# A change to a kernel

A Trainium2 kernel in Tile for eight cores. Each change is traced through the code before it is run; then its result is given, and at the end why.

## The inputs

From the reference program:

~~~python
D_MODEL = 2048
BATCH = 1
SEQ = 256
DEPTH = 2
HEAD_DIM = 128
N_HEADS = D_MODEL // HEAD_DIM
MIX_WIDTH = N_HEADS * HEAD_DIM
N_SB_HEADS = N_HEADS // 2
N_FOX_HEADS = N_HEADS - N_SB_HEADS
SB_WIDTH = N_SB_HEADS * HEAD_DIM
FOX_WIDTH = N_FOX_HEADS * HEAD_DIM
P_IN = 3 * SB_WIDTH + 4 * FOX_WIDTH + N_FOX_HEADS
D_FF = (11 * D_MODEL) // 4
N_EXPERTS = 8
TOP_K = 2
D_FF_EXPERT = D_MODEL // 2
BLOCK_Q = 128
N_QUERY_CHUNKS = 8
NORM_EPS = 1e-6
kernel_name = "hybrid_stickbreak_fox_moe_trunk"
_drawn_inputs = setup_float32
def setup_float32(seed: int = 0) -> dict:
    key = jax.random.key(0)
    ks = jax.random.split(key, 20)
    n_dense = (DEPTH + 1) // 2
    n_moe = DEPTH // 2
    nrm = jax.random.normal
    f32 = jnp.float32
    def gain(k, shape):
        return 1.0 + 0.02 * nrm(k, shape, f32)
    return {
        "x": nrm(ks[0], (BATCH, SEQ, D_MODEL), f32),
        "attn_norm": gain(ks[1], (DEPTH, D_MODEL)),
        "w_in": nrm(ks[2], (DEPTH, D_MODEL, P_IN), f32) * D_MODEL ** -0.5,
        "b_forget": 0.1 * nrm(ks[3], (DEPTH, N_FOX_HEADS), f32),
        "fox_q_norm": gain(ks[4], (DEPTH, HEAD_DIM)),
        "fox_k_norm": gain(ks[5], (DEPTH, HEAD_DIM)),
        "sb_out_norm": gain(ks[6], (DEPTH, SB_WIDTH)),
        "fox_out_norm": gain(ks[7], (DEPTH, FOX_WIDTH)),
        "w_out": nrm(ks[8], (DEPTH, MIX_WIDTH, D_MODEL), f32) * MIX_WIDTH ** -0.5,
        "ffn_norm": gain(ks[9], (DEPTH, D_MODEL)),
        "dense_w_gate": nrm(ks[10], (n_dense, D_MODEL, D_FF), f32) * D_MODEL ** -0.5,
        "dense_w_up": nrm(ks[11], (n_dense, D_MODEL, D_FF), f32) * D_MODEL ** -0.5,
        "dense_w_down": nrm(ks[12], (n_dense, D_FF, D_MODEL), f32) * D_FF ** -0.5,
        "router_w": nrm(ks[13], (n_moe, D_MODEL, N_EXPERTS), f32) * D_MODEL ** -0.5,
        "moe_w_gate": nrm(ks[14], (n_moe, N_EXPERTS, D_MODEL, D_FF_EXPERT), f32) * D_MODEL ** -0.5,
        "moe_w_up": nrm(ks[15], (n_moe, N_EXPERTS, D_MODEL, D_FF_EXPERT), f32) * D_MODEL ** -0.5,
        "moe_w_down": nrm(ks[16], (n_moe, N_EXPERTS, D_FF_EXPERT, D_MODEL), f32) * D_FF_EXPERT ** -0.5,
        "final_norm": gain(ks[17], (D_MODEL,)),
    }
def setup_float32(seed=0):
    import zlib
    import numpy as np
    out = dict(_drawn_inputs(seed))
    spreads = {}
    factors = {'fox_q_norm': 7.249, 'fox_k_norm': 4.584, 'fox_out_norm': 2.913, 'final_norm': 2.826}
    for name, (base, spread) in spreads.items():
        noise = np.random.default_rng([zlib.crc32(name.encode()), seed]).standard_normal(out[name].shape)
        drawn = base * np.exp(spread * noise) if base else spread * noise
        out[name] = __import__('jax').numpy.asarray(drawn.astype(out[name].dtype))
    for name, factor in factors.items():
        out[name] = (out[name] * factor).astype(out[name].dtype)
    return out
def setup_inputs():
    return {k: jnp.asarray(v).astype(jnp.bfloat16) for k, v in setup_float32(0).items()}
~~~

## The kernel

This version passes the check below.

~~~python
import concourse.tile as tile
import concourse.bass as bass
from concourse import mybir
BF = mybir.dt.bfloat16
HF = mybir.dt.float16
F32 = mybir.dt.float32
ALU = mybir.AluOpType
ACT = mybir.ActivationFunctionType
AX = mybir.AxisListType
A8 = ("core_a", "core_b", "hbm")
GROUPS = [list(range(8))]
P = 128
EPS = 1e-6
SCALE = 128 ** -0.5
NEG = -30000.0
NX = 11
CAP = 64
def input_shard_spec():
    return {
        "attn_norm": (None, A8),
        "ffn_norm": (None, A8),
        "final_norm": (A8,),
        "sb_out_norm": (None, A8),
        "fox_out_norm": (None, A8),
        "b_forget": (None, A8),
        "w_out": (None, None, A8),
        "dense_w_gate": (None, None, A8),
        "dense_w_up": (None, None, A8),
        "dense_w_down": (None, A8, None),
        "router_w": (None, A8, None),
        "moe_w_gate": (None, A8, None, None),
        "moe_w_up": (None, A8, None, None),
        "moe_w_down": (None, A8, None, None),
    }
def kernel(tc, ins, outs):
    nc = tc.nc
    out = outs[0]
    pid = nc.sync.partition_id()
    pidv = nc.vector.partition_id()
    pidp = nc.tensor.partition_id()
    slot_to = [(8 + j - pidv) % 8 for j in range(7)]
    slot_of = [y + (pidv + (y + 1)) // 8 for y in range(7)]
    from contextlib import ExitStack
    with ExitStack() as st:
        wp = st.enter_context(tc.sbuf_pool(name="wp", bufs=1))
        cp = st.enter_context(tc.sbuf_pool(name="cp", bufs=1))
        ap_ = st.enter_context(tc.sbuf_pool(name="ap", bufs=2))
        mp = st.enter_context(tc.psum_pool(name="mp", bufs=1))
        xn = cp.tile([P, 2, 256], BF, name="xn")
        gr0 = cp.tile([4, P], BF, name="gr0")
        gr = cp.tile([14, P], BF, name="gr")
        wf = cp.tile([P, 3, 2, 8], BF, name="wf")
        bfr = cp.tile([1, 2], BF, name="bfr")
        with nc.allow_non_contiguous_dma(reason="small"):
            nc.sync.dma_start(out=xn[:], in_=ins["x"][0, :, bass.ds(pid * 256, 256)].rearrange("(b p) c -> p b c", p=P))
            nc.scalar.dma_start(out=gr0[:], in_=ins["attn_norm"].rearrange("l (j p) -> (l j) p", p=P))
            for l in range(2):
                nc.sync.dma_start(out=wf[:, l], in_=ins["w_in"][l, bass.ds(pid * 256, 256), 7168:7176].rearrange("(j p) e -> p j e", p=P))
        nc.scalar.preload_act_table_set("natural_log_exp_and_others")
        def late_loads():
            with nc.allow_non_contiguous_dma(reason="small"):
                nc.sync.dma_start(out=gr[0:4, :], in_=ins["ffn_norm"].rearrange("l (j p) -> (l j) p", p=P))
                nc.sync.dma_start(out=gr[4:6, :], in_=ins["final_norm"].rearrange("(j p) -> j p", p=P))
                nc.sync.dma_start(out=gr[6:8, :], in_=ins["sb_out_norm"][:, :])
                nc.sync.dma_start(out=gr[8:10, :], in_=ins["fox_out_norm"][:, :])
                nc.sync.dma_start(out=gr[10:12, :], in_=ins["fox_q_norm"][:, :])
                nc.sync.dma_start(out=gr[12:14, :], in_=ins["fox_k_norm"][:, :])
                nc.sync.dma_start(out=wf[:, 2], in_=ins["router_w"][0].rearrange("(j p) e -> p j e", p=P))
                nc.sync.dma_start(out=bfr[:], in_=ins["b_forget"].rearrange("l o -> o l"))
        hist = []
        clock = [4.0]
        w_at = {}
        def wdma(key, cost, o, i):
            d = nc.sync.dma_start(out=o, in_=i)
            clock[0] += cost
            w_at.setdefault(key, []).append(clock[0])
            if len(hist) >= 2:
                tc.add_manual_dep(d.ins, hist[-2].ins.name, mybir.DependencyInfo(mybir.DependencyClass.Sync, mybir.DependencyReason.DATA), reason="throttle")
            hist.append(d)
        win = {}
        wout = {}
        def load_attn(l, tag):
            w = wp.tile([P, 16, 896], BF, name=f"win{l}", tag=tag)
            win[l] = w
            src = ins["w_in"][l].rearrange("(t p) c -> p t c", p=P)
            for k in range(8):
                if l == 0 and k == 2:
                    late_loads()
                wdma(f"in{l}", 1.5, w[:, 2 * k:2 * k + 2, :], src[:, 2 * k:2 * k + 2, bass.ds(pid * 896, 896)])
            wo = wp.tile([P, 8, 2, 256], BF, name=f"wout{l}", tag=f"wout{l}")
            wout[l] = wo
            for j in range(2):
                wdma(f"out{l}", 1.9, wo[:, :, j, :], ins["w_out"][l, j * 1024:(j + 1) * 1024, :].rearrange("(r p) c -> p r c", p=P))
        def split(key, o, i, n):
            step = 16 // n
            for k in range(n):
                wdma(key, 2.88e6 / n / 290e3, o[:, k * step:(k + 1) * step], i[:, k * step:(k + 1) * step])
        load_attn(0, "a")
        wg0 = wp.tile([P, 16, 704], BF, name="wg0", tag="c")
        split("dg", wg0[:], ins["dense_w_gate"][0].rearrange("(t p) c -> p t c", p=P), 8)
        wu0 = wp.tile([P, 16, 704], BF, name="wu0", tag="d")
        split("du", wu0[:], ins["dense_w_up"][0].rearrange("(t p) c -> p t c", p=P), 8)
        wd0 = wp.tile([P, 6, 2048], BF, name="wd0", tag="e")
        for t in range(5):
            wdma("dd", 1.8, wd0[:, t], ins["dense_w_down"][0, t * P:(t + 1) * P, :])
        wdma("dd", 0.9, wd0[0:64, 5], ins["dense_w_down"][0, 640:704, :])
        load_attn(1, "f")
        ua = wp.tile([P, 7, 2, 1024], BF, name="ua", tag="a")
        ub = wp.tile([P, 2, 2, 1024], BF, name="ub", tag="wout0")
        uc = wp.tile([P, 5, 2, 1024], BF, name="uc", tag="c")
        ud = wp.tile([P, 5, 2, 1024], BF, name="ud", tag="d")
        ue = wp.tile([P, 6, 2048], BF, name="ue", tag="e")
        gsrc = ins["moe_w_gate"][0, 0].rearrange("(u t p) c -> p u t c", p=P, t=2)
        usrc = ins["moe_w_up"][0, 0].rearrange("(u t p) c -> p u t c", p=P, t=2)
        gu_ = [ua[:, k] for k in range(7)] + [ub[:, 0]]
        uu_ = [uc[:, k] for k in range(5)] + [ud[:, k] for k in range(3)]
        du_ = [ud[:, 3 + k].rearrange("p t c -> p (t c)") for k in range(2)] + [ue[:, k] for k in range(6)]
        for k in range(8):
            wdma("mg", 1.8, gu_[k], gsrc[:, k])
        for q in range(2):
            for k in range(8):
                wdma(f"mu{q}", 0.9, uu_[k][:, :, q * 512:(q + 1) * 512], usrc[:, k, :, q * 512:(q + 1) * 512])
        for k in range(8):
            wdma("md", 1.8, du_[k], ins["moe_w_down"][0, 0, k * P:(k + 1) * P, :])
        g = nc.gpsimd
        ident = cp.tile([P, P], F32, name="ident")
        g.memset(ident[:], 0.0)
        g.affine_select(out=ident[:], in_=ident[:], compare_op=ALU.not_equal, fill=1.0, base=0, pattern=[[-1, P]], channel_multiplier=1)
        identb = cp.tile([P, P], BF, name="identb")
        nc.vector.tensor_copy(identb[:], ident[:])
        identh = cp.tile([P, P], HF, name="identh")
        nc.vector.tensor_copy(identh[:], ident[:])
        ones = cp.tile([P, P], F32, name="ones")
        nc.vector.memset(ones[:], 1.0)
        nones = cp.tile([P, P], HF, name="nones")
        nc.vector.memset(nones[:], -1.0)
        onesb = cp.tile([P, P], BF, name="onesb")
        nc.vector.memset(onesb[:], 1.0)
        ntri = cp.tile([P, P], HF, name="ntri")
        g.affine_select(out=ntri[:], in_=nones[:], compare_op=ALU.is_ge, fill=0.0, base=0, pattern=[[-1, P]], channel_multiplier=1)
        onesh = cp.tile([P, P], HF, name="onesh")
        nc.vector.memset(onesh[:], 1.0)
        triu = cp.tile([P, P], HF, name="triu")
        g.affine_select(out=triu[:], in_=onesh[:], compare_op=ALU.is_ge, fill=0.0, base=0, pattern=[[1, P]], channel_multiplier=-1)
        epsd = cp.tile([P, P], F32, name="epsd")
        nc.vector.tensor_scalar_mul(epsd[:], ident[:], 128 * EPS)
        zb = cp.tile([P, P], BF, name="zb")
        nc.vector.memset(zb[:], 0.0)
        nms = cp.tile([P, P], BF, name="nms")
        g.affine_select(out=nms[:], in_=zb[:], compare_op=ALU.is_gt, fill=NEG, base=0, pattern=[[1, P]], channel_multiplier=-1)
        nmf = cp.tile([P, P], BF, name="nmf")
        g.affine_select(out=nmf[:], in_=zb[:], compare_op=ALU.is_ge, fill=NEG, base=0, pattern=[[-1, P]], channel_multiplier=1)
        hids = [cp.tile([P, 8, P], HF, name=f"hid{b}") for b in range(2)]
        for b in range(2):
            g.memset(hids[b][64:128, 5, :], 0.0)
        g.memset(wd0[64:128, 5], 0.0)
        epst = cp.tile([P, 1], F32, name="epst")
        nc.vector.memset(epst[:], EPS)
        def ps(b, tag="mm", dt=F32):
            return mp.tile([P, 512 if dt == F32 else 1024], dt, name=f"ps_{tag}{b}", tag=f"{tag}{b}", bufs=2 if tag == "mm" else 1)
        def sb(shape, dt, name, tag=None, bufs=1):
            return ap_.tile(list(shape), dt, name=name, tag=tag or name, bufs=bufs)
        def w1(name, b, n=256):
            return sb([P, n], F32, f"{name}{b}", "w1", 10)
        def h5(name, b, dt=HF, n=256):
            return sb([P, n], dt, f"{name}{b}", "h5", 14)
        def big(name, b, shape, dt):
            return sb(shape, dt, f"{name}{b}", f"big{b}", 1)
        gn = cp.tile([P, 18], F32, name="gn")
        gqs = cp.tile([P, 2], F32, name="gqs")
        wfg = cp.tile([P, 3, 2, 8], F32, name="wfg")
        bff = cp.tile([1, 2], F32, name="bff")
        bfo = cp.tile([P, 2], F32, name="bfo")
        def fold(i):
            for j in range(2):
                gi = (0, 2, 6)[i] + j
                nc.vector.tensor_scalar_mul(wfg[:, i, j, :], wf[:, i, j, :], gn[:, gi:gi + 1])
        def early_prep():
            gps = ps(0, "sm", BF)
            nc.tensor.transpose(gps[:, 0:4], gr0[:], identb[0:4, 0:4])
            nc.vector.tensor_copy(gn[:, 0:4], gps[:, 0:4])
        def late_prep():
            gps = ps(0, "sm", BF)
            nc.tensor.transpose(gps[:, 0:14], gr[:], identb[0:14, 0:14])
            nc.vector.tensor_copy(gn[:, 4:18], gps[:, 0:14])
            nc.vector.tensor_scalar_mul(gqs[:], gn[:, 14:16], SCALE)
            fold(1)
            fold(2)
            nc.vector.tensor_copy(bff[:], bfr[:])
            bps = ps(1, "sm")
            nc.tensor.matmul(bps[:, 0:2], ones[0:1, :], bff[:], start=True, stop=True)
            nc.vector.tensor_copy(bfo[:], bps[:, 0:2])
        msgs = [cp.tile([P, 140], F32, name=f"msg{b}") for b in range(2)]
        for b in range(2):
            nc.vector.memset(msgs[b][:, 128:140], 0.0)
        iota1 = cp.tile([P, P], F32, name="iota1")
        g.iota(iota1[:], pattern=[[1, P]], base=1, channel_multiplier=0, allow_small_or_imprecise_dtypes=True)
        hfin = [cp.tile([P, 2, P], F32, name=f"hfin{b}") for b in range(2)]
        hres = [cp.tile([P, 2, P], F32, name=f"hres{b}") for b in range(2)]
        flat = lambda t: t.rearrange("p j t -> p (j t)")
        def rsqrt(o, i, scale):
            nc.scalar.activation(o, i, ACT.Ln, bias=epst[:], scale=scale)
            nc.scalar.activation(o, o, ACT.Exp, scale=-0.5)
        MM = 0.066
        AGT = 3.2
        rbuf = [[cp.tile([P, 8, 140], F32, name=f"rb{b}{k}") for k in range(2)] for b in range(2)]
        cc = st.enter_context(tc.collective(replica_groups=GROUPS, shared_outs=[r[:] for rr in rbuf for r in rr], sems=NX * 2))
        turn = [0, 0]
        def exchange(b, mine, n, dt, **kw):
            k = turn[b]
            turn[b] += 1
            full = rbuf[b][k % 2]
            view = full[:].rearrange("p r f -> p (r f)")
            view = (view if dt == F32 else view.bitcast(HF))[:, 0:8 * n].rearrange("p (r f) -> p r f", r=8)
            sem = cc.sems[b * NX + k]
            i = cc.remote_dma_broadcast_einops(view, mine, remote_sem=sem, **kw)
            cc.wait_inc(sem, i, acquire=[view])
            return view
        def allgather(b, mine, n, nm):
            return exchange(b, mine, n, mine.dtype, repeat="R p f -> S p R f")
        def row_stats(b, h, wi):
            sq = w1("sq", b)
            nc.scalar.activation(sq[:], flat(h[:]), ACT.Square)
            sps = ps(b, "sm")
            nm = 1
            if wi is not None:
                nm = 9
                for j in range(2):
                    nc.tensor.matmul(sps[:, 1:9], h[:, j, :], wfg[:, wi, j, :], start=(j == 0), stop=(j == 1))
            for j in range(2):
                nc.tensor.matmul(sps[:, 0:1], sq[:, j * P:(j + 1) * P], ones[:, 0:1], start=(j == 0), stop=(j == 1))
            return sps, nm
        def send_norm(b, gi, wi):
            m = msgs[b]
            msg = m[:, 0:128].bitcast(HF)
            nc.vector.tensor_scalar_mul(msg[:, 0:P], hres[b][:, 0, :], gn[:, gi:gi + 1])
            nc.vector.tensor_scalar_mul(msg[:, P:2 * P], hres[b][:, 1, :], gn[:, gi + 1:gi + 2])
            sps, nm = row_stats(b, hres[b], wi)
            nc.vector.tensor_copy(m[:, 128:128 + nm], sps[:, 0:nm])
            return allgather(b, m[:], 140, "rcv")
        def send_nat(b, h, gi, wi):
            hg = h5("fhg", b)
            for j in range(2):
                nc.vector.tensor_scalar_mul(hg[:, j * P:(j + 1) * P], h[:, j, :], gn[:, gi + j:gi + j + 1])
            m = msgs[b]
            tps = ps(b, "at", HF)
            for j in range(2):
                nc.tensor.transpose(tps[:, j * P:(j + 1) * P], hg[:, j * P:(j + 1) * P], identh[:])
            sps, nm = row_stats(b, h, wi)
            nc.vector.tensor_copy(m[:, 0:128].bitcast(HF)[:, 0:256], tps[:, 0:256])
            nc.vector.tensor_copy(m[:, 128:128 + nm], sps[:, 0:nm])
            return allgather(b, m[:], 140, "rcv")
        def stats(b, rcv, n=9):
            s = sb([P, 12], F32, f"st{b}")
            nc.vector.tensor_reduce(out=s[:, 0:n], in_=rcv[:, :, 128:128 + n].rearrange("p r e -> p e r"), op=ALU.add, axis=AX.X)
            rstd = sb([P, 1], F32, f"rstd{b}")
            rsqrt(rstd[:], s[:, 0:1], 1.0 / 2048)
            return s, rstd
        def bcast(b, col, nm):
            dg = h5("dg", b, F32, P)
            nc.vector.tensor_scalar_mul(dg[:], ident[:], col)
            bp = ps(b, "sm")
            nc.tensor.matmul(bp[:, 0:P], ones[:], dg[:], start=True, stop=True)
            R = sb([P, P], F32, f"{nm}{b}")
            nc.scalar.copy(R[:], bp[:, 0:P])
            return R
        def ktiles(rcv):
            rb = rcv[:, :, 0:128].bitcast(HF)
            return lambda t: rb[:, t // 2, (t % 2) * P:(t % 2 + 1) * P]
        def attention(l, b, rcv, cache):
            w = win[l]
            kt = ktiles(rcv)
            arr = w_at[f"in{l}"]
            acc = [ps(b), ps(b)]
            def mm(j, t, first):
                nc.tensor.matmul(acc[j // 4][:, (j % 4) * P:(j % 4 + 1) * P], w[:, t, j * P:(j + 1) * P], kt(t), start=first, stop=(t == 15), skip_group_check=True)
            s = None
            snd = big("snd", b, [P, 8, P], F32)
            nc.vector.memset(snd[:], 0.0)
            if l == 0:
                for t in range(16):
                    yield ("at", arr[t // 2])
                    for j in range(7):
                        mm(j, t, t == 0 and j % 4 == 0)
                    if t == 0:
                        s, rstd = stats(b, rcv)
                    yield ("pe", 7 * MM)
            else:
                for j in range(7):
                    yield ("at", arr[7])
                    for t in range(16):
                        mm(j, t, t == 0 and j % 4 == 0)
                    if j == 0:
                        s, rstd = stats(b, rcv)
                    yield ("pe", 16 * MM)
            for j in range(7):
                nc.vector.tensor_copy(snd[:, bass.ds(slot_to[j], 1), :].rearrange("p s t -> p (s t)"), acc[j // 4][:, (j % 4) * P:(j % 4 + 1) * P])
            rec = exchange(b, snd[:], P, F32, rearrange="R p S f -> S p R f")
            R = bcast(b, rstd[:], "R")
            if l == 0 and b == 0:
                late_prep()
            f4 = sb([P, 4], F32, f"f4{b}")
            nc.vector.scalar_tensor_tensor(f4[:, 0:1], s[:, bass.ds(pidv + 1, 1)], rstd[:], bfo[:, l:l + 1], ALU.mult, ALU.add)
            nc.vector.tensor_scalar(f4[:, 2:3], f4[:, 0:1], -1.0, 0.0, ALU.mult, ALU.max)
            nc.vector.scalar_tensor_tensor(f4[:, 1:2], f4[:, 2:3], 2.0, f4[:, 0:1], ALU.mult, ALU.add)
            nc.scalar.activation(f4[:, 1:2], f4[:, 1:2], ACT.Exp, scale=-1.0)
            nc.scalar.activation(f4[:, 1:2], f4[:, 1:2], ACT.Ln, bias=1.0)
            nc.vector.tensor_add(f4[:, 3:4], f4[:, 1:2], f4[:, 2:3])
            nlf = sb([P, P], HF, f"nlf{b}")
            nc.vector.tensor_scalar_mul(nlf[:], ones[:], f4[:, 3:4])
            yield ("pe", 0.3)
            yield ("lat", 1.6 + AGT, 0)
            part = lambda y: rec[:, bass.ds(slot_of[y], 1), :].rearrange("p s t -> p (s t)")
            kv = sb([P, 512], F32, f"kv{b}")
            sbqk = kv[:, 0:128].bitcast(HF).rearrange("p (a t) -> p a t", a=2)
            nc.vector.scalar_tensor_tensor(sbqk[:, 0, :], part(0), SCALE, R[:], ALU.mult, ALU.mult)
            nc.vector.tensor_mul(sbqk[:, 1, :], part(1), R[:])
            fqf = w1("fqf", b)
            nc.vector.tensor_mul(fqf[:, 0:P], part(3), R[:])
            nc.vector.tensor_mul(fqf[:, P:256], part(4), R[:])
            fsq = w1("fsq", b)
            nc.scalar.activation(fsq[:], fqf[:], ACT.Square)
            vT = h5("vT", b)
            nc.vector.tensor_mul(vT[:, 0:P], part(2), R[:])
            nc.vector.tensor_mul(vT[:, P:256], part(5), R[:])
            sg = sb([P, P], F32, f"sg{b}")
            nc.vector.tensor_mul(sg[:], part(6), R[:])
            while 0 not in cache and b == 1:
                yield ("pe", 0)
            cache[b, "k"] = sbqk
            n = b + 1
            z = ps(b, "at")
            for kb in range(n):
                o = z[:, kb * P:(kb + 1) * P]
                nc.tensor.matmul(o, cache[kb, "k"][:, 1, :], sbqk[:, 0, :], start=(kb == 0), stop=(kb != b), skip_group_check=True)
                if kb == b:
                    nc.tensor.matmul(o, identb[:], nms[:], start=False, stop=True, skip_group_check=True)
            az = w1("az", b)
            nc.scalar.activation(az[:, 0:n * P], z[:, 0:n * P], ACT.Abs)
            nc.scalar.activation(az[:, 0:n * P], az[:, 0:n * P], ACT.Exp, scale=-1.0)
            nc.scalar.activation(az[:, 0:n * P], az[:, 0:n * P], ACT.Ln, bias=1.0)
            sp = h5("sp", b)
            nc.vector.scalar_tensor_tensor(sp[:, 0:n * P], z[:, 0:n * P], 0.0, az[:, 0:n * P], ALU.max, ALU.add)
            yield ("pe", 3 * MM, 0)
            yield ("lat", 0.5, 0)
            fps = ps(b, "sm")
            nc.tensor.matmul(fps[:, 0:256], ones[:], fsq[:], start=True, stop=True)
            rq = w1("rq", b)
            rsqrt(rq[:], fps[:, 0:256], 1.0 / 128)
            fxqk = kv[:, 128:384].rearrange("p (a t) -> p a t", a=2)
            nc.vector.scalar_tensor_tensor(fxqk[:, 0, :], fqf[:, 0:P], gqs[:, l:l + 1], rq[:, 0:P], ALU.mult, ALU.mult)
            nc.vector.scalar_tensor_tensor(fxqk[:, 1, :], fqf[:, P:2 * P], gn[:, 16 + l:17 + l], rq[:, P:2 * P], ALU.mult, ALU.mult)
            yield ("pe", 8 * MM, 0)
            vps = ps(b, "sm", HF)
            for h in range(2):
                nc.tensor.transpose(vps[:, h * P:(h + 1) * P], vT[:, h * P:(h + 1) * P], identh[:])
            v = kv[:, 384:512].bitcast(HF)
            nc.vector.tensor_copy(v[:], vps[:, 0:256])
            yield ("pe", 2 * MM, 0)
            yield ("lat", 0.5, 0)
            for kb in range(n):
                for jb in range(kb, n):
                    nc.tensor.matmul(z[:, kb * P:(kb + 1) * P], (ntri if jb == kb else nones)[:], sp[:, jb * P:(jb + 1) * P], start=False, stop=(jb == n - 1), skip_group_check=True)
            wT = h5("wT", b)
            nc.scalar.activation(wT[:, 0:n * P], z[:, 0:n * P], ACT.Exp)
            cache[b, "f"] = fxqk
            cache[b, "v"] = v
            cache[b, "n"] = nlf
            cache[b] = True
            L = ps(b)
            for kb in range(n):
                o = L[:, kb * P:(kb + 1) * P]
                nc.tensor.matmul(o, fxqk[:, 0, :], cache[kb, "f"][:, 1, :], start=True, stop=False)
                if kb == b:
                    nc.tensor.matmul(o, identb[:], nmf[:], start=False, stop=False)
                for jb in range(kb + 1):
                    nc.tensor.matmul(o, cache[jb, "n"][:], (triu if jb == kb else onesh)[:], start=False, stop=(jb == kb))
            sm = sb([P, 4], F32, f"sm{b}")
            nc.vector.tensor_reduce(out=sm[:, 0:1], in_=L[:, 0:n * P], op=ALU.max, axis=AX.X, negate=True)
            pb = h5("pb", b)
            nc.scalar.activation(pb[:, 0:n * P], L[:, 0:n * P], ACT.Exp, bias=sm[:, 0:1], accum_out=sm[:, 1:2])
            nc.vector.tensor_scalar(sm[:, 2:3], sm[:, 1:2], sm[:, 1:2], 128 * EPS, ALU.mult, ALU.mult)
            ds = h5("ds", b, F32, P)
            nc.vector.tensor_scalar_mul(ds[:], ident[:], sm[:, 2:3])
            nc.scalar.activation(sg[:], sg[:], ACT.Exp, scale=-1.0)
            nc.vector.tensor_scalar_min(sg[:], sg[:], 1e18)
            nc.scalar.activation(sg[:], sg[:], ACT.Ln, bias=1.0)
            nc.scalar.activation(sg[:], sg[:], ACT.Exp, scale=-1.0)
            oT = ps(b, "at")
            for kb in range(n):
                nc.tensor.matmul(oT[:, 0:P], cache[kb, "v"][:, 0:P], wT[:, kb * P:(kb + 1) * P], start=(kb == 0), stop=(kb == n - 1))
            osq = h5("osq", b, BF)
            yield ("pe", 28 * MM, 0)
            yield ("lat", 1.1, 0)
            pt = ps(b, "sm", HF)
            for kb in range(n):
                nc.tensor.transpose(pt[:, kb * P:(kb + 1) * P], pb[:, kb * P:(kb + 1) * P], identh[:])
            pT = h5("pT", b)
            nc.vector.tensor_copy(pT[:, 0:n * P], pt[:, 0:n * P])
            yield ("pe", 2 * MM, 0)
            yield ("lat", 0.5, 0)
            for kb in range(n):
                nc.tensor.matmul(oT[:, P:2 * P], cache[kb, "v"][:, P:2 * P], pT[:, kb * P:(kb + 1) * P], start=(kb == 0), stop=(kb == n - 1))
            nc.scalar.activation(osq[:], oT[:, 0:256], ACT.Square)
            yield ("pe", 2 * MM, 0)
            yield ("lat", 0.6, 0)
            oss = ps(b, "sm")
            nc.tensor.matmul(oss[:, 0:P], onesb[:], osq[:, 0:P], start=True, stop=False)
            nc.tensor.matmul(oss[:, 0:P], ones[:], epsd[:], start=False, stop=True)
            nc.tensor.matmul(oss[:, P:256], ones[:], ds[:], start=True, stop=False)
            nc.tensor.matmul(oss[:, P:256], onesb[:], osq[:, P:256], start=False, stop=True)
            ors = w1("ors", b)
            nc.scalar.activation(ors[:], oss[:, 0:256], ACT.Ln, scale=1.0 / 128)
            nc.scalar.activation(ors[:], ors[:], ACT.Exp, scale=-0.5)
            om = h5("om", b)
            nc.vector.tensor_mul(sg[:], sg[:], ors[:, P:256])
            nc.vector.scalar_tensor_tensor(om[:, 0:P], oT[:, 0:P], gn[:, 10 + l:11 + l], ors[:, 0:P], ALU.mult, ALU.mult)
            nc.vector.scalar_tensor_tensor(om[:, P:256], oT[:, P:256], gn[:, 12 + l:13 + l], sg[:], ALU.mult, ALU.mult)
            orcv = allgather(b, om[:], 256, "orcv")
            yield ("pe", 10 * MM)
            yield ("lat", 1.2 + AGT)
            yield ("at", w_at[f"out{l}"][0])
            w = wout[l]
            hp = ps(b)
            for c in range(2):
                for t in range(16):
                    nc.tensor.matmul(hp[:, c * P:(c + 1) * P], w[:, t // 2, t % 2, c * P:(c + 1) * P], orcv[:, t // 2, (t % 2) * P:(t % 2 + 1) * P], start=(t == 0), stop=(t == 15))
                yield ("pe", 16 * MM)
            yield ("lat", 0.4, 0)
            hf = flat(hres[b][:])
            nc.vector.tensor_add(hf, hp[:, 0:256], hf)
        def act_group(b, gu, R, Ru, hid, nt, parts=P):
            m = parts
            N = nt * P
            f = lambda t: t.rearrange("p (a t) -> p a t", t=P)
            br = lambda r: r[0:m, :].unsqueeze(1).to_broadcast([m, nt, P])
            x = w1("gx", b)[0:m, 0:N]
            u = w1("gu", b)[0:m, 0:N]
            e = w1("ge", b)[0:m, 0:N]
            nc.vector.tensor_mul(f(x), f(gu[0:m, 0:N]), br(R))
            nc.scalar.activation(e, x, ACT.Exp, scale=-1.0)
            nc.vector.tensor_mul(f(u), f(gu[0:m, N:2 * N]), br(Ru))
            nc.vector.tensor_scalar_min(e, e, 1e18)
            nc.scalar.activation(e, e, ACT.Ln, bias=1.0)
            nc.scalar.activation(e, e, ACT.Exp, scale=-1.0)
            nc.vector.tensor_mul(u, u, x)
            nc.vector.tensor_mul(hid, u, e)
        def ffn_down(b, hid, kt, w, arr):
            ym = big("ym", b, [P, 8, 256], HF)
            for q in range(4):
                yield ("at", arr)
                yp = ps(b)
                for c in range(4):
                    ct = q * 4 + c
                    for t in range(kt):
                        nc.tensor.matmul(yp[:, c * P:(c + 1) * P], w[t][:, ct * P:(ct + 1) * P], hid[:, t, :], start=(t == 0), stop=(t == kt - 1))
                    if c == 3:
                        dst = ym[:, 2 * q:2 * q + 2, :].rearrange("p s c -> p (s c)")
                        if q % 2 == 0:
                            nc.scalar.copy(dst, yp[:])
                        else:
                            nc.vector.tensor_copy(dst, yp[:])
                    if c % 2 == 1:
                        yield ("pe", 2 * kt * MM)
            yield from reduce_partials(b, ym, hres[b])
        def reduce_partials(b, ym, dst):
            yr = exchange(b, ym[:], 256, HF, rearrange="R p S f -> S p R f")
            yield ("lat", 0.5 + AGT, 0)
            sp_ = ps(b, "sm")
            for r in range(8):
                nc.tensor.matmul(sp_[:, 0:256], identh[:], yr[:, r, :], start=(r == 0), stop=(r == 7))
            nc.vector.tensor_add(flat(dst[:]), sp_[:, 0:256], flat(hres[b][:]))
            yield ("pe", 16 * MM, 0)
            yield ("lat", 0.5, 0)
        def dense(b, rcv):
            kt = ktiles(rcv)
            hid = hids[b]
            R = None
            for q in range(3):
                gu = ps(b)
                n = 2 if q < 2 else 1
                for i, wv in enumerate((wg0, wu0)):
                    yield ("at", w_at["du"][-1] if i else w_at["dg"][-1])
                    for c in range(n):
                        m = 2 * q + c
                        for t in range(16):
                            nc.tensor.matmul(gu[:, (i * n + c) * P:(i * n + c + 1) * P], wv[:, t, m * P:(m + 1) * P], kt(t), start=(t == 0), stop=(t == 15))
                        if R is None:
                            s, rstd = stats(b, rcv, 1)
                        yield ("pe", 16 * MM)
                    if R is None:
                        R = bcast(b, rstd[:], "R")
                if q == 2:
                    for i, wv in enumerate((wg0, wu0)):
                        for t in range(16):
                            nc.tensor.matmul(gu[0:64, (2 + i) * P:(3 + i) * P], wv[:, t, 640:704], kt(t), start=(t == 0), stop=(t == 15))
                        yield ("pe", 16 * MM)
                act_group(b, gu, R[:], R[:], flat(hid[:, 2 * q:2 * q + n, :]), n)
                if q == 2:
                    act_group(b, gu[:, 256:512], R[:], R[:], hid[0:64, 5, :], 1, 64)
            yield ("lat", 1.7)
            yield from ffn_down(b, hid, 6, [wd0[:, t] for t in range(6)], w_at["dd"][5])
        def moe(b, rcv):
            mt = rcv[:, :, 0:128].bitcast(HF)
            s, rstd = stats(b, rcv)
            lg = sb([P, 8], F32, f"lg{b}")
            nc.vector.tensor_scalar_mul(lg[:], s[:, 1:9], rstd[:])
            m8 = sb([P, 8], F32, f"m8{b}")
            nc.vector.max(m8[:], lg[:])
            sel = sb([P, 8], HF, f"sel{b}")
            nc.vector.tensor_scalar(sel[:], lg[:], m8[:, 1:2], None, ALU.is_ge)
            cps = ps(b, "sm")
            nc.tensor.matmul(cps[:, 0:1], triu[:], sel[:, bass.ds(pidp, 1)], start=True, stop=True)
            gt = sb([P, 8], F32, f"gt{b}")
            nm = sb([P, 8], F32, f"nm{b}")
            nc.vector.tensor_scalar(nm[:, 4:5], lg[:, bass.ds(pidv, 1)], m8[:, 1:2], rstd[:], ALU.is_ge, ALU.mult)
            nc.vector.tensor_copy(nm[:, 5:6], cps[:, 0:1])
            Pr = sb([P, CAP], HF, f"Pr{b}")
            nc.vector.tensor_scalar(Pr[:], iota1[:, 0:CAP], nm[:, 5:6], nm[:, 4:5], ALU.is_equal, ALU.mult)
            yield ("pe", 0.1, 0)
            yield ("lat", 0.6, 0)
            kv = sb([P, 512], F32, f"kv{b}")
            mT = kv[:].bitcast(HF).rearrange("p (t c) -> p t c", c=CAP)
            for i in range(2):
                gp = ps(b)
                for t in range(8):
                    k = i * 8 + t
                    nc.tensor.matmul(gp[:, t * CAP:(t + 1) * CAP], mt[:, k // 2, (k % 2) * P:(k % 2 + 1) * P], Pr[:], start=True, stop=True)
                dst = mT[:, 8 * i:8 * i + 8, :].rearrange("p t c -> p (t c)")
                if i == 0:
                    nc.vector.tensor_copy(dst, gp[:])
                else:
                    nc.scalar.copy(dst, gp[:])
            nc.vector.tensor_scalar_mul(nm[:, 0:1], m8[:, 0:1], -1.0)
            ex = sb([P, 8], F32, f"ex{b}")
            nc.scalar.activation(ex[:], lg[:], ACT.Exp, bias=nm[:, 0:1])
            nc.vector.scalar_tensor_tensor(gt[:], lg[:], m8[:, 1:2], ex[:], ALU.is_ge, ALU.mult, accum_out=nm[:, 1:2])
            nc.vector.reciprocal(nm[:, 2:3], nm[:, 1:2])
            nc.vector.tensor_mul(nm[:, 3:4], gt[:, bass.ds(pidv, 1)], nm[:, 2:3])
            Pg = sb([P, CAP], HF, f"Pg{b}")
            nc.vector.tensor_scalar(Pg[:], iota1[:, 0:CAP], nm[:, 5:6], nm[:, 3:4], ALU.is_equal, ALU.mult)
            yield ("pe", 16 * MM / 2)
            yield ("lat", 0.8)
            hid = hids[b]
            w8 = lambda t: t.rearrange("p (a t) -> p a t", t=CAP)
            for q in range(2):
                gu = ps(b)
                for i, w in enumerate((gu_, uu_)):
                    for c in range(4):
                        yield ("at", w_at[f"mu{q}"][7] if i else w_at["mg"][7])
                        ft = q * 4 + c
                        for t in range(16):
                            nc.tensor.matmul(gu[:, (i * 4 + c) * CAP:(i * 4 + c + 1) * CAP], w[t // 2][:, t % 2, ft * P:(ft + 1) * P], mT[:, t, :], start=(t == 0), stop=(t == 15))
                        yield ("pe", 16 * MM / 2)
                e = w1("ge", b)
                u = w1("gu", b)
                nc.scalar.activation(e[:], gu[:, 0:256], ACT.Exp, scale=-1.0)
                nc.vector.tensor_copy(u[:], gu[:, 256:512])
                nc.vector.tensor_scalar_min(e[:], e[:], 1e18)
                nc.scalar.activation(e[:], e[:], ACT.Ln, bias=1.0)
                nc.scalar.activation(e[:], e[:], ACT.Exp, scale=-1.0)
                nc.vector.tensor_mul(u[:], gu[:, 0:256], u[:])
                nc.vector.tensor_mul(hid[:, 4 * q:4 * q + 4, 0:CAP], w8(u[:]), w8(e[:]))
                if q == 0:
                    tps = ps(b, "sm", HF)
                    nc.tensor.transpose(tps[0:CAP, 0:P], Pg[:], identh[:])
                    S = sb([CAP, P], HF, f"S{b}")
                    nc.vector.tensor_copy(S[:], tps[0:CAP, 0:P])
            yield ("lat", 1.5)
            ym = big("ym", b, [P, 8, 256], HF)
            yn = rbuf[b][(turn[b] - 1) % 2][0:CAP].rearrange("p r f -> p (r f)").bitcast(HF)[:, 0:2048]
            def scatter(q):
                sc = ps(b, "at")
                for c in range(4):
                    nc.tensor.matmul(sc[:, c * P:(c + 1) * P], yn[:, q * 512 + c * P:q * 512 + (c + 1) * P], S[:], start=True, stop=True)
                dst = ym[:, 2 * q:2 * q + 2, :].rearrange("p s c -> p (s c)")
                if q % 2 == 0:
                    nc.vector.tensor_copy(dst, sc[:])
                else:
                    nc.scalar.copy(dst, sc[:])
            for q in range(4):
                yield ("at", w_at["md"][7])
                yp = ps(b)
                for t in range(8):
                    nc.tensor.matmul(yp[0:CAP, :], hid[:, t, 0:CAP], du_[t][:, q * 512:(q + 1) * 512], start=(t == 0), stop=(t == 7))
                    if t % 4 == 3:
                        yield ("pe", 16 * MM)
                if q % 2 == 0:
                    nc.scalar.copy(yn[:, q * 512:(q + 1) * 512], yp[0:CAP, :])
                else:
                    nc.vector.tensor_copy(yn[:, q * 512:(q + 1) * 512], yp[0:CAP, :])
                if q > 0:
                    scatter(q - 1)
                    yield ("pe", 4 * MM)
            yield ("lat", 0.7, 0)
            scatter(3)
            yield ("pe", 4 * MM)
            yield from reduce_partials(b, ym, hfin[b])
        def final(b):
            rcv = send_nat(b, hfin[b], 8, None)
            yield ("lat", 1.0 + AGT, 0)
            s, rstd = stats(b, rcv, 1)
            o = big("o", b, [P, 8, 256], BF)
            nc.vector.tensor_scalar_mul(o[:, 0:4], rcv[:, 0:4, 0:128].bitcast(HF), rstd[:])
            nc.scalar.activation(o[:, 4:8], rcv[:, 4:8, 0:128].bitcast(HF), ACT.Copy, scale=rstd[:])
            nc.sync.dma_start(out=out[0, b * P:(b + 1) * P, :], in_=o[:].rearrange("p r c -> p (r c)"))
        caches = [{}, {}]
        def block(b):
            tp_ = ps(b, "sm", BF)
            for j in range(2):
                nc.tensor.transpose(tp_[:, j * P:(j + 1) * P], xn[:, b, j * P:(j + 1) * P], identb[:])
            nc.vector.tensor_copy(flat(hres[b][:]), tp_[:, 0:256])
            if b == 0:
                early_prep()
                fold(0)
            for l in range(2):
                rcv = send_norm(b, 2 * l, l)
                yield ("pe", 0.5)
                yield ("lat", 1.5 + AGT)
                yield from attention(l, b, rcv, caches[l])
                if l == 0:
                    rcv = send_norm(b, 4, None)
                else:
                    rcv = send_nat(b, hres[b], 6, 2)
                yield ("pe", 0.5, 0)
                yield ("lat", 1.5 + AGT, 0 if l else 1)
                yield from (dense if l == 0 else moe)(b, rcv)
            yield from final(b)
        with tc.manual_schedule(engines={mybir.EngineType.PE}):
            T = 0.0
            live = {b: block(b) for b in range(2)}
            ready = {b: 0.0 for b in range(2)}
            kinds = {b: 0 for b in range(2)}
            while live:
                ok = [b for b in live if ready[b] <= T + 1e-9]
                if not ok:
                    T = min(ready[b] for b in live)
                    continue
                b = min(ok, key=lambda q: (kinds[q], turn[q], q))
                try:
                    kind, x, *cls = next(live[b])
                    kinds[b] = cls[0] if cls else 1
                except StopIteration:
                    del live[b]
                    continue
                if kind == "pe":
                    T += x
                    if x == 0:
                        ready[b] = T + 0.3
                elif kind == "lat":
                    ready[b] = T + x
                else:
                    ready[b] = max(T, x)
~~~

## The check

Each version is built for the chip and then run in the instruction-level simulator with its race detector on. The run must end, and the outputs must be finite and agree with the reference within bounds. A version can fail by a data race, a semaphore race, a deadlock, NaN or inf, wrong values, a read of memory that it has not written, or a refusal by the build. The simulator fills memory that was never written with NaN and refuses most reads of bytes that still belong to an earlier tile. Tile gives a tile its slot at its first write; tiles of one tag take their slots in the order in which the code first writes them, while other ready work may be reordered; a deadlock over slots is found when the kernel is built. The race detector takes semaphore waits and drains, with what follows from them, as order. Queue order serves between TensorE's matmuls and transposes, except in the row-tile case below; on another engine it does not order a compute instruction's write after an earlier compute instruction's read, whatever the distance. It also counts as data races, when nothing orders them, two engines on one PSUM bank and 32-partition quadrant, reads included; two matmuls from different row tiles of one tiling mode into one bank and quadrant; and two Pool instructions in which different Q7 cores both read or both write the same 16 partitions, the cores being counted from each operand's start partition. A wait on an engine's compute instruction covers its earlier compute instructions. Most reads of SBUF or PSUM bytes last written under another tensor's name are refused, padding included.

## Change 1, to the kernel above

~~~diff
--- before.py
+++ after.py
@@ -636,7 +636,7 @@
                 if not ok:
                     T = min(ready[b] for b in live)
                     continue
-                b = min(ok, key=lambda q: (kinds[q], turn[q], q))
+                b = min(ok, key=lambda q: (kinds[q], turn[q] - 2 * (q == 0), q))
                 try:
                     kind, x, *cls = next(live[b])
                     kinds[b] = cls[0] if cls else 1
~~~

### Trace

1. The diff has one hunk, the picker key: `turn[q]` becomes `turn[q] - 2 * (q == 0)`. No tile, bank, semaphore, shape or index is edited. It changes the order in which the generators `block(0)` and `block(1)` are traced, so also the PE order fixed by `manual_schedule` and the first-write order of every tag used by both blocks.

2. Do semaphores or `rbuf` depend on the interleave? `exchange` uses `cc.sems[b * NX + k]` and `rbuf[b][k % 2]`, both per block. Each block makes 11 exchanges (five in layer 0, five in layer 1, one final), which equals `NX`. A block's own sequence is untouched. Closed by `turn[b] += 1`, which is per block.

3. PSUM tags carry the block: `tag=f"{tag}{b}"`, mm 2 + at 1 + sm 1 per block, 8 banks in total. No PSUM tile is read across blocks. Closed.

4. What does block 1 read from block 0? `cache[kb, "k"]`, `"f"` and `"v"` are views of `kv = sb([P, 512], F32, f"kv{b}")`, and `cache[jb, "n"]` is `nlf{b}`. `sb` defaults to `bufs=1`. In `moe`, `kv = sb([P, 512], F32, f"kv{b}")` takes the same single slot for `mT`. So block 1's layer-1 reads of block 0's `kv0` must come before block 0's `moe` fills `kv0`. Does the new picker keep that order? Only the `while 0 not in cache` line guards it, and that guards the other direction.

5. Weight times by the clock: `in0` 5.5 to 16, `out0` 17.9, last `dg` 29.73, last `du` 39.66, `dd[5]` 49.56, last `in1` 61.56, last `mg` 79.76. First trips: both blocks send at T=0.5 and 1.0 and are ready at 5.7. Block 0 ends its QKV at about 17.25 (turn 2), block 1 at 20.78. In layer 0, block 0 sets its cache by about 26 and block 1 does its `kv0` reads by about 30, while block 0 has only turn 2 or 3. Layer 0's cache is safe, since `kv0` is written next in layer 1.

6. Middle: block 0 enters `dense` at 42.67 with turn 4 and block 1 is ready at 45.79 with turn 4. Key (1,2) against (1,4): block 0 runs all 12 chunks of 1.056, to 55.34. Block 1 does two chunks, then block 0's down projection runs 57.45 to 63.79 (turn 5). Block 0's reduction and `send_norm` bring turn 6 at 70.63. Block 1 ends its gate/up work at 75.91.

7. At 75.91 the keys are (1,4,0) and (1,4,1). The tie goes to block 0, which runs its seven layer-1 projections to 83.30 (turn 7). Block 1 is then in `ffn_down` with turn 4. Block 0's attention yields are kind 0 and go first: `om` is sent at 95.71 (turn 8), and `send_nat` at 103.28 (turn 9, ready 108.48 with kind 0). Block 1 reaches turn 5 at about 94.3 and turn 6 at 99.74, and begins its layer-1 projections at 104.94.

8. At 109.16 block 1 has done four of seven `j` chunks. Block 0 is kind 0 and enters `moe`: `("pe", 0.1, 0)`, then `("lat", 0.6, 0)`, ready 109.86. After block 1's fifth chunk (110.32), block 0 traces `kv = sb(...)` and `nc.vector.tensor_copy(dst, gp[:])` into `mT`. Block 1 has not yet traced `nc.tensor.matmul(o, cache[kb, "k"][:, 1, :], ...)`, which reads the old `kv0`.

9. Does this close a cycle? Block 1 takes the next two chunks, sends its turn 7 at 112.96, and sleeps until about 118.06. Block 0 wakes at 114.06, and `mg[7]` at 79.76 has passed, so its gate matmuls reading `mT[:, t, :]` are traced from 114.06 on. Block 1's `z` matmuls are therefore later in the fixed PE order. Writing `mT` needs the only `kv0` slot; the old tile is released only after all its accessors, including block 1's `z`, `L` and `oT` matmuls; those stand behind the gate matmuls on PE; the gate matmuls need `mT`. The cycle is closed. The margin is several units of T, so rounding in the hand times does not move it.

10. Remaining places: `nlf0` is written only in the two attentions, and block 1's layer-0 reads at about 30 precede block 0's layer-1 write near 83. That closes. The shared `w1` (10) and `h5` (14) tags hold short-lived tiles consumed within their own block; they matter less than step 9.

11. Weighing: the `kv0` cycle follows from fixed numbers and a fixed PE order, so it is met on every schedule, before any simulation. Block 1 reading another tile's data in `kv0` would require the slot to be handed over before its last reader, which the release rule excludes. The forecast is a slot deadlock found when the kernel is built.

Verdict before the run: it deadlocks (chance of passing: 4 in 100).

### Result

The version deadlocked.

~~~text
concourse.bass_interp.DeadlockException: Deadlock detected!
Tile kv0_2010 (needed by I-2020, InstTensorCopy from kernel.py::531) is waiting for a slot of tag 'kv0' (without tag= or offset=, a tile's tag is its name) of pool 'ap' (bufs=1); all of that tag's slots are held by kv0_1701.
If the tiles on a line above must be live at the same time, raise bufs= for their tag or give some of them another tag.
Core 0, ins I-2096, InstMatmult from kernel.py::553 deadlocked waiting for instruction I-2020, InstTensorCopy from kernel.py::531 to complete in instruction I-2096
Core 0, ins I-2097, InstMatmult from kernel.py::553 deadlocked waiting for instruction I-2020, InstTensorCopy from kernel.py::531 to complete in instruction I-2097
Core 0, ins I-2097, InstMatmult from kernel.py::553 deadlocked waiting for instruction I-2096, InstMatmult from kernel.py::553 to start in instruction I-2097
Core 0, ins I-2098, InstMatmult from kernel.py::553 deadlocked waiting for instruction I-2097, InstMatmult from kernel.py::553 to start in instruction I-2098
Core 0, ins I-2101, InstMatmult from kernel.py::553 deadlocked waiting for instruction I-2020, Ins
~~~

## Trying a fix

Step 9 found it: kv0_2010 is the mT tile that I-2020 (line 531) fills, kv0_1701 is block 0's cached layer-1 tile, and I-2096 to I-2101 (line 553) are gate matmuls behind I-2020. The message is cut there. The mT tile needs another slot.

~~~diff
--- before.py
+++ after.py
@@ -520,5 +520,5 @@
             yield ("pe", 0.1, 0)
             yield ("lat", 0.6, 0)
-            kv = sb([P, 512], F32, f"kv{b}")
+            kv = big("mT", b, [P, 512], F32)
             mT = kv[:].bitcast(HF).rearrange("p (t c) -> p t c", c=CAP)
             for i in range(2):
~~~

In big0 the order is snd, mT, ym, all of block 0; the gate and up matmuls precede the scatter that fills ym, so kv0 stays with block 1's readers and no cycle forms. SBUF does not grow: mT takes 2048 of the tag's 4096 bytes, where a second kv slot would overrun the roughly 1.7 KB left. The risk is a hidden cycle in w1 or h5, but their live counts look below 10 and 14. Chance of passing: 88 in 100.

The patched version passed the check.

The run confirms that a slot of `big{b}` for `mT` breaks the cycle, and no further cycle appeared in `w1` or `h5`; the patched version was not run on a chip. The patch cures the fault for the check and keeps the biased picker whole. It adds two waits: `mT` now waits for the slot of `snd`, and `ym` for the readers of `mT`. A guard in `moe` would be another place, untested.

## Why change 1 failed

Deciding rule: Tile releases a slot only after all accessors of its tile, and `manual_schedule` fixes the PE order. So on a one-slot tag, the last PE reader of the old tile must be traced before any matmul that needs the next tile. Before the change, the unbiased `turn[q]` kept the blocks close enough for that. The bias of `- 2 * (q == 0)` favours block 0 among yields of one kind until it is more than two turns ahead.

On a chip. The build stops while the instructions are being ordered, so no program exists and nothing reaches a chip.

The trace in hindsight. The forecast was right, by the real cause: step 4 found the shared slot, and steps 8 and 9 closed the cycle.

Recounted, the weight times, the 11 exchanges and 55.34 hold; 75.91, 83.30, 110.32, 114.06 and 118.06 hold to within 0.02.

Step 5's "send at T=0.5 and 1.0" is false: each send is traced before its `("pe", 0.5)` yield, at 0 and 0.5. Both are still ready at 5.7. Its "`kv0` reads by about 30" is false too: block 1's last layer-0 read, the second `oT` matmul on `cache[0, "v"]`, is traced at about 32.3. Block 0 then has turn 3, so the conclusion stands.

Step 6's turn 6 "at 70.63" has the same slip: `send_norm` is traced at about 70.12, and T is 70.62 only after its `("pe", 0.5)` yield. In step 7, block 1 is not yet in `ffn_down` at 83.30: it still has its `("lat", 1.7)` yield to make and enters `ffn_down` at about 85.3. It reaches turn 5 at about 94.5, not 94.3. None of these moves steps 8 and 9.

Step 3's claim that the PSUM tags carry the block misses `bps = ps(1, "sm")`, which block 0's `late_prep` writes and reads under block 1's tag. Its sentence that no PSUM tile is read across blocks still holds.

The failing build stopped before anything was simulated. The patched version keeps the same picker and the same yields and passed, which bears out the layer-0 order of step 5 and the closing of `nlf0`, `w1` and `h5` in step 10.

To carry over. When a change alters the picker that interleaves two blocks on a manually scheduled PE, check each one-slot tile that the other block reads: its last reader on PE, and every matmul that a reader on another engine waits for, must be traced before any matmul that depends on the tag's next tile.
